# A change to a kernel

A Trainium2 kernel in Tile. Each change is traced through the code before it is run; then its result is given, and at the end why.

## The inputs

From the reference program:

~~~python
D_MODEL = 1024
BATCH = 1
SEQ = 128
DEPTH = 2
DEC_BATCH = 1
DEC_SEQ = 128
PAST_LEN = 128
GRID_W = 64
N_ATTN = 4
DH_ATTN = 64
W_ATTN = N_ATTN * 2 * DH_ATTN
N_FOUR = 4
DG_FOUR = 128
W_FOUR = N_FOUR * DG_FOUR
N_MLSTM = 4
DH_MLSTM = 128
W_MLSTM = N_MLSTM * DH_MLSTM
N_GATE = 4 * N_MLSTM
P_IN = 3 * W_ATTN + W_FOUR + 4 * W_MLSTM + N_GATE
SPLIT_AT = (W_ATTN, 2 * W_ATTN, 3 * W_ATTN, 3 * W_ATTN + W_FOUR,
            3 * W_ATTN + W_FOUR + W_MLSTM, 3 * W_ATTN + W_FOUR + 2 * W_MLSTM,
            3 * W_ATTN + W_FOUR + 3 * W_MLSTM, 3 * W_ATTN + W_FOUR + 4 * W_MLSTM)
N_BRANCH = 3
D_FF = 2816
N_MOD = 9
CHUNK = 64
Q_BLOCK = 128
ROPE_BASE = 10000.0
ROPE_AXIS_PAIRS = DH_ATTN // 4
ATTN_SCALE = DH_ATTN ** -0.5
MLSTM_K_SCALE = DH_MLSTM ** -0.5
EPS = 1e-6
kernel_name = 'hybrid_diffattn_fnet_mlstm_macaron_step'
~~~

The reference program's inputs, by name, type and shape:

~~~text
x_prompt: float32 [1, 128, 1024]
x_sample: float32 [1, 128, 1024]
cache_k: float32 [1, 2, 4, 128, 128]
cache_v: float32 [1, 2, 4, 128, 128]
state_C: float32 [1, 2, 2, 4, 128, 128]
state_n: float32 [1, 2, 2, 4, 128]
state_m: float32 [1, 2, 2, 4]
c: float32 [1, 1024]
c_ctx: float32 [1024]
w_ada: float32 [2, 1024, 9216]
b_ada: float32 [2, 9216]
g_norm: float32 [2, 3, 1024]
w_ffn1_in: float32 [2, 1024, 5632]
w_ffn1_out: float32 [2, 2816, 1024]
w_ffn2_in: float32 [2, 1024, 5632]
w_ffn2_out: float32 [2, 2816, 1024]
w_in: float32 [2, 1024, 4112]
b_mgate: float32 [2, 16]
attn_lambda: float32 [2, 4, 64]
g_attn_sub: float32 [2, 128]
g_mlstm: float32 [2, 128]
w_branch_gate: float32 [2, 1024, 3072]
w_br_attn: float32 [2, 512, 1024]
w_br_four: float32 [2, 512, 1024]
w_br_mlstm: float32 [2, 512, 1024]
w_out: float32 [2, 1024, 1024]
g_final: float32 [1024]
~~~

## The kernel

This version passes the check below. Parts that the changes do not touch are left out, as marked.

~~~python
from contextlib import ExitStack
import math
import numpy as np
import concourse.bass as bass
import concourse.tile as tile
from concourse import mybir
from concourse._compat import with_exitstack
F32 = mybir.dt.float32
F32R = mybir.dt.float32r
BF16 = mybir.dt.bfloat16
AF = mybir.ActivationFunctionType
ALU = mybir.AluOpType
AX = mybir.AxisListType
P = 128
D = 1024
KD = D // P
T = 128
DEPTH = 2
H = 4
DFF = 2816
NF = DFF // P
N_MOD = 9
EPS = 1e-6
GRID_W = 64
ROPE_BASE = 10000.0
NEG = -1e30
MK_SCALE = 128.0 ** -0.5
ATT_SCALE = 64.0 ** -0.5
N_RAW = 6
N_SPLIT = 6
N_BLK = 17
N_T2 = 8
BRANCHES = (1, 0, 2)
VERBOSE = False
# ... lines 35 to 80 left out
    def __init__(self, src, k, f):
        self.src, self.k, self.f = src, k, f
        self.shape = [P, k, f]
        self.tile = None
        self.left = 0
class Unit:
    def __init__(self, chunk, k0, k1, f0, f1, split=True):
        self.chunk, self.k0, self.k1, self.f0, self.f1 = chunk, k0, k1, f0, f1
        self.split = split
        self.hi = self.lo = None
        chunk.left += 1
    def raw(self):
        return self.chunk.tile[:, self.k0:self.k1, self.f0:self.f1]
class Step:
    def __init__(self, fn, units=(), pump=True, lanes=False, ahead=()):
        self.fn, self.units, self.pump, self.lanes = fn, list(units), pump, lanes
        self.ahead = list(ahead)
@with_exitstack
def trunk_kernel(ctx: ExitStack, tc: tile.TileContext, a: dict):
    nc = tc.nc
    PSUM = bass.MemoryType.PSUM
    const = ctx.enter_context(tc.tile_pool(name="const", bufs=1))
    rawp = ctx.enter_context(tc.tile_pool(name="raw", bufs=N_RAW))
    wp = ctx.enter_context(tc.tile_pool(name="wsplit", bufs=N_SPLIT))
    blkp = ctx.enter_context(tc.tile_pool(name="blk", bufs=N_BLK))
    tp = ctx.enter_context(tc.tile_pool(name="tmp", bufs=2))
    psp = ctx.enter_context(tc.tile_pool(name="ps", bufs=1, space=PSUM))
    ctx.enter_context(tc.manual_schedule())
    ve, ac, pe, po = nc.vector, nc.scalar, nc.tensor, nc.gpsimd
    def blk(shape, name, dt=F32):
        return blkp.tile(shape, dt, tag="blk", name=name)
    def tmp(shape, name, dt=F32, bufs=2):
        return tp.tile(shape, dt, tag=name, name=name, bufs=bufs)
    def t2(shape, name, dt=F32):
        return tp.tile(shape, dt, tag="t2", name=name, bufs=N_T2)
    def pm(shape):
        return psp.tile(shape, F32, tag="m", name="pm", bufs=3)
    def pd(shape):
        return psp.tile(shape, F32, tag="d", name="pd", bufs=1)
    def pa(shape):
        return psp.tile(shape, F32, tag="a", name="pa", bufs=2)
    def pb(shape):
        return psp.tile(shape, F32, tag="b", name="pb", bufs=2)
    cst = const.tile([P, C_MF], F32, name="cst")
# ... lines 125 to 127 left out
    bm = cst[0:36, C_BM:C_BM + 4]
    def mm(out, lhsT, rhs, start=True, stop=True):
        pe.matmul(out, lhsT, rhs, start=start, stop=stop)
    def mm3(out, sh, sl, mh, ml, start, stop):
        pe.matmul(out, sh, mh, start=start, stop=False)
        pe.matmul(out, sh, ml, start=False, stop=False)
        pe.matmul(out, sl, mh, start=False, stop=stop)
    def trans(out, in_, n=128):
        pe.transpose(out, in_, ident[:n, :n])
    def flat(t):
        return t.rearrange("p a b -> p (a b)")
    def hilo(src, hi, lo):
        ac.copy(hi, src)
        ve.tensor_sub(lo, src, hi.bitcast(F32))
    G = [slice(0, T), slice(T, 2 * T)]
    par = blk([P, 256], "par")
    xnat = [blk([P, D], f"xnat{g}") for g in range(2)]
    gb = const.tile([36, 3 * DEPTH], F32, name="gb")
    nc.sync.dma_start(out=par, in_=a["par"])
    nc.sync.dma_start(out=cst[:, 0:C_CS], in_=a["cst"][:, 0:C_CS])
    ac.dma_start(out=xnat[0], in_=a["x_prompt"][0])
    ac.dma_start(out=xnat[1], in_=a["x_sample"][0])
    ones = const.tile([P, P], F32, name="ones")
    po.memset(ones, 1.0)
    expo = const.tile([P, 8], F32, name="expo")
    po.memset(expo, -0.5)
    cTp = const.tile([P, KD, 32], F32, name="cTp")
    po.memset(cTp, 0.0)
    po.dma_start(out=gb, in_=a["gb"])
    xT = const.tile([P, KD, 2 * T], F32, name="xT")
    parT = [const.tile([P, 124], F32, name="parT0"), const.tile([P, 112], F32, name="parT1")]
    mods = {}
    for l in range(DEPTH):
        for m in range(N_MOD):
            mods[l, m] = const.tile([P, KD, 2], F32, name=f"mod{l}_{m}")
    gfin = parT[0][:, 96:104]
    gsub = const.tile([P, DEPTH], F32, name="gsub")
    lamn = const.tile([P, DEPTH], F32, name="lamn")
    identb = const.tile([P, P], BF16, name="identb")
    maskb = const.tile([P, 2, P], BF16, name="maskb")
# ... lines 168 to 170 left out
    late = []
    def add(fn, units=(), pump=True, ln=False, ahead=()):
        steps.append(Step(fn, units, pump, ln, ahead))
    def pump_lanes(which=(0, 1, 2)):
        moved = False
        for ln in [lanes[i] for i in which]:
            while ln:
                try:
                    next(ln[0])
                    moved = True
                    break
                except StopIteration:
                    ln.pop(0)
        return moved
    def mid():
        if run["lanes"]:
            pump_lanes((0,))
    def s_params():
        t0 = pa([P, 124])
        trans(t0, par[0:124, 0:128], 124)
        ac.activation(cTp[:, :, 0:2].rearrange("p k g -> p g k"),
                      t0[:, 108:124].rearrange("p (g k) -> p g k", g=2), AF.Silu)
        ve.tensor_copy(parT[0], t0)
        t1 = pa([P, 112])
        trans(t1, par[0:112, 128:256], 112)
        ve.tensor_copy(parT[1], t1)
    late_in = {}
    def s_loads():
        late_in["msk"] = t2([P, 2, P], "msk")
        late_in["lamp"] = t2([P, DEPTH, 4, 64], "lamp")
        po.dma_start(out=late_in["lamp"], in_=a["attn_lambda"].partition_broadcast(P))
        po.dma_start(out=cst[:, C_CS:C_MF], in_=a["cst"][:, C_CS:C_MF])
        po.dma_start(out=late_in["msk"], in_=a["cst"][:, C_MF:C_END].rearrange("p (d t) -> p d t", d=2))
    def s_params2():
        msk, lamp = late_in["msk"], late_in["lamp"]
        for l in range(DEPTH):
            lam_init = 0.8 - 0.6 * math.exp(-0.3 * l)
            ve.tensor_scalar(gsub[:, l:l + 1], parT[0][:, 104 + l:105 + l], 1.0 - lam_init, None,
                             op0=ALU.mult)
        ve.tensor_copy(identb, ident)
        ve.tensor_copy(maskb, msk)
        lpp = t2([P, DEPTH, 2, 64], "lpp")
        ve.tensor_mul(lpp, lamp[:, :, 0:4:2, :], lamp[:, :, 1:4:2, :])
        ls = tmp([P, DEPTH, 2], "ls", bufs=1)
        ve.reduce_sum(ls, lpp, axis=AX.X)
        le = tmp([P, DEPTH, 2], "le", bufs=1)
        ac.activation(le, ls, AF.Exp)
        ve.tensor_sub(lamn, le[:, :, 1], le[:, :, 0])
# ... lines 219 to 221 left out
    def x_in():
        for g in range(2):
            for k4 in range(2):
                t = pm([P, 4, P])
                for i in range(4):
                    trans(t[:, i, :], xnat[g][:, (4 * k4 + i) * P:(4 * k4 + i + 1) * P])
                (ve.tensor_copy if k4 else ac.copy)(xT[:, 4 * k4:4 * k4 + 4, G[g]], t)
    def mod_steps(l, m):
        st = {}
        out = []
        for j in range(4):
            ch = Chunk(a["w_ada"][l, j * 256:(j + 1) * 256, m * D:(m + 1) * D], 2, D)
            u = Unit(ch, 0, 2, 0, D, split=False)
            def fn(u=u, j=j):
                if j == 0:
                    st["ps"] = pd([P, 256])
                raw = u.raw()
                for e in range(2):
                    k = 2 * j + e
                    for q in range(4):
                        mm(st["ps"][32 * q:32 * q + 32, :], cTp[:, k, :],
                           raw[:, e, 256 * q:256 * q + 256], start=(k == 0), stop=(k == KD - 1))
                if j == 3:
                    st["ev"] = tmp([P, 256], "adaev", bufs=1)
                    ac.copy(st["ev"], st["ps"])
            out.append((fn, [u]))
        def post():
            sp_ = pd([P, 2, 8])
            for c in range(2):
                mm(sp_[:, c, :], st["ev"][:, c * P:(c + 1) * P], sel8)
            o = mods[l, m].rearrange("p (q c) g -> p c q g", c=2)
            bT = parT[l][:, m * KD:(m + 1) * KD].unsqueeze(2).to_broadcast([P, KD, 2])
            n = m // 3
            ve.tensor_copy(o, sp_.rearrange("p c (q g) -> p c q g", g=2))
            o = mods[l, m]
            ve.tensor_add(o, o, bT)
            if m % 3 == 1:
                gT = parT[l][:, 72 + n * KD:72 + (n + 1) * KD].unsqueeze(2).to_broadcast([P, KD, 2])
                ve.scalar_tensor_tensor(o, o, 1.0, gT, op0=ALU.add, op1=ALU.mult)
            elif m % 3 == 2 and m != 5:
                ve.tensor_scalar(o, o, 0.5, None, op0=ALU.mult)
        out.append((post, []))
        return out
    class Norm:
        def __init__(self, scale, shift):
            self.scale, self.shift = scale, shift
            self.y = self.sum = self.last = None
        def begin(self, early=True):
            if self.scale is None:
                self.y = [blk([P, 4, 256], f"y{i}") for i in range(2)]
            else:
                self.y = ()
                self.yh = [blk([P, 4, 258], f"yh{i}", F32R) for i in range(2)]
                self.yl = [blk([P, 4, 258], f"yl{i}", F32R) for i in range(2)]
                if early:
                    self.shifts()
        def square(self, k):
            if k == 0:
                self.sum = tmp([P, 256], "nsum", bufs=1)
                ac.activation(self.sum, xT[:, k, :], AF.Square)
                return
            sq = tmp([P, 256], "nsq")
            ac.activation(sq, xT[:, k, :], AF.Square)
            if k < KD - 1:
                po.tensor_add(self.sum, self.sum, sq)
            else:
                self.last = sq
        def block(self, k):
            if self.y is None:
                self.begin()
            i, r = k // 4, k % 4
            if self.scale is None:
                ve.tensor_scalar(self.y[i][:, r, :], xT[:, k, :], gfin[:, k:k + 1], None, op0=ALU.mult)
                return
            y = t2([P, 256], "y")
            ac.activation(y[:, G[0]], xT[:, k, G[0]], AF.Copy, scale=self.scale[:, k, 0:1])
            ve.tensor_scalar(y[:, G[1]], xT[:, k, G[1]], self.scale[:, k, 1:2], None, op0=ALU.mult)
            hilo(y, self.yh[i][:, r, 0:256], self.yl[i][:, r, 0:256])
        def shifts(self, k0=0, k1=KD):
            for i in range(2):
                ks = [k for k in range(k0, k1) if k // 4 == i]
                if ks:
                    r = slice(ks[0] % 4, ks[-1] % 4 + 1)
                    s = self.shift[:, ks[0]:ks[-1] + 1, :]
                    h = self.yh[i][:, r, 256:258]
                    ve.tensor_copy(h, s)
                    ve.tensor_sub(self.yl[i][:, r, 256:258], s, h.bitcast(F32))
        def yk(self, k):
            return self.yh[k // 4][:, k % 4, :], self.yl[k // 4][:, k % 4, :]
        def stats(self):
            ss = pb([P, 2])
            for g in range(2):
                mm(ss[:, g:g + 1], self.sum[:, G[g]], ones[:, 0:1], start=True, stop=False)
                mm(ss[:, g:g + 1], self.last[:, G[g]], ones[:, 0:1], start=False, stop=True)
            var = tmp([P, 2], "var")
            ve.tensor_scalar(var, ss, 1.0 / D, EPS, op0=ALU.mult, op1=ALU.add)
            self.rstd = tmp([P, 2], "rstd")
            po.tensor_tensor(self.rstd, var, expo[:, 0:2], op=ALU.pow)
        def spread(self):
            dg = tmp([P, 2, P], "dg", bufs=1)
            ve.tensor_scalar(dg[:, 0, :], ident, self.rstd[:, 0:1], None, op0=ALU.mult)
            ac.activation(dg[:, 1, :], ident, AF.Copy, scale=self.rstd[:, 1:2])
            bc = pb([P, 256])
            mm(bc, ones, flat(dg))
            self.bc = tmp([P, 256], "bcs", bufs=1)
            ac.copy(self.bc, bc)
        def apply(self):
            uh = [blk([P, 4, 256], f"uh{i}", F32R) for i in range(2)]
            ul = [blk([P, 4, 256], f"ul{i}", F32R) for i in range(2)]
            U.h, U.l = uh, ul
            vs = {}
            for k in range(KD + 1):
                if k < KD:
                    i, r = k // 4, k % 4
                    v = vs[k] = t2([P, 256], "v")
                    ve.tensor_mul(v, xT[:, k, :], self.bc)
                    for g in range(2):
                        ac.activation(v[:, G[g]], v[:, G[g]], AF.Identity, scale=self.scale[:, k, g:g + 1],
                                      bias=self.shift[:, k, g:g + 1])
                    ac.copy(uh[i][:, r, :], v)
                if k > 0:
                    i, r = (k - 1) // 4, (k - 1) % 4
                    ve.tensor_sub(ul[i][:, r, :], vs.pop(k - 1), uh[i][:, r, :].bitcast(F32))
    class U:
        h = l = None
    def uk(k):
        return U.h[k // 4][:, k % 4, :], U.l[k // 4][:, k % 4, :]
    def first_tiles():
        return [pm([P, 258]), pm([P, 258]), pa([P, 258]), pa([P, 258])]
    def first_k(norm, k, us, ps):
        xh, xl = norm.yk(k)
        for u, p_ in zip(us, ps):
            mm3(p_, u.hi[:, k, :], u.lo[:, k, :], xh, xl, k == 0, k == KD - 1)
    def first(norm, us, done):
        ps = first_tiles()
        for k in range(KD):
            first_k(norm, k, us, ps)
            if k == 1:
                norm.stats()
            if k == 3:
                norm.spread()
                pump_split()
        norm.apply()
        done(norm, ps)
    def scaled(norm, p_):
        c = tmp([P, 2], "fc", bufs=4)
        ve.tensor_copy(c, p_[:, 256:258])
        t = t2([P, 256], "ft")
        ve.tensor_mul(t, p_[:, 0:256], norm.bc)
        return t, c
    def b8_units(src, c0):
        ch = Chunk(src[:, c0:c0 + 256], 8, 256)
        return [Unit(ch, 0, 8, i * P, (i + 1) * P) for i in range(2)]
    def prod8(out, u, xk):
        hi, lo = u.hi, u.lo
        for k in range(8):
            xh, xl = xk(k)
            mm3(out, hi[:, k, :], lo[:, k, :], xh, xl, k == 0, k == 7)
            if k == 3:
                mid()
    def residual(k, ps, gate, norm):
        for g in range(2):
            ve.scalar_tensor_tensor(xT[:, k, G[g]], ps[:, G[g]], gate[:, k, g:g + 1], xT[:, k, G[g]],
                                    op0=ALU.mult, op1=ALU.add)
        def rest():
            norm.square(k)
            norm.block(k)
        late.append(rest)
    def ffn_units(l, which, jj):
        w = a[f"w_ffn{which}_in"][l]
        ua, ug = b8_units(w, 256 * jj), b8_units(w, DFF + 256 * jj)
        return [ua[0], ug[0], ua[1], ug[1]]
    def add_ffn(l, which, norm, norm_next, mods_, begun=None):
        w_out = a[f"w_ffn{which}_out"][l]
        gate = mods[l, 2 if which == 1 else 8]
        hT = {}
        def h_tiles(j):
            i = j // 4
            if i not in hT:
                n = min(4, NF - 4 * i)
                hT[i] = (blk([P, n, 256], f"hh{i}", F32R), blk([P, n, 256], f"hl{i}", F32R))
            return hT[i]
        def put(j, n, s):
            hh, hl = h_tiles(j)
            r = j % 4
            late.append(lambda: hilo(s, flat(hh[:, r:r + n, :]), flat(hl[:, r:r + n, :])))
        def first_done(norm, ps):
            for i in range(2):
                ta, ca = scaled(norm, ps[2 * i])
                tg, cg = scaled(norm, ps[2 * i + 1])
                for g in range(2):
                    ac.activation(ta[:, G[g]], ta[:, G[g]], AF.Silu, bias=ca[:, g:g + 1])
                    ve.scalar_tensor_tensor(ta[:, G[g]], tg[:, G[g]], cg[:, g:g + 1], ta[:, G[g]],
                                            op0=ALU.add, op1=ALU.mult)
                put(i, 1, ta)
        n_pair = NF // 2
        p0 = len(steps)
        for jj in range(n_pair):
            if jj == 4 and l == 0 and which == 1:
                add(s_params2)
            if jj == 0:
                if begun is not None:
                    begun(first_done)
                else:
                    us = ffn_units(l, which, 0)
                    add(lambda us=us: first(norm, us, first_done), us)
            else:
                us = ffn_units(l, which, jj)
                st = {}
                for n_, (nm, i) in enumerate((("a", 0), ("a", 1), ("g", 0), ("g", 1))):
                    def fn(nm=nm, u=us[2 * i + (nm == "g")], i=i, st=st, jj=jj):
                        if nm not in st:
                            st[nm] = pm([P, 512])
                        prod8(st[nm][:, i * 256:(i + 1) * 256], u, uk)
                        if i == 1:
                            if nm == "a":
                                st["s"] = t2([P, 512], "silu")
                                ac.activation(st["s"], st["a"], AF.Silu)
                            else:
                                ve.tensor_mul(st["s"], st["s"], st["g"])
                                put(2 * jj, 2, st["s"])
                    add(fn, [us[2 * i + (nm == "g")]])
        spread_into(p0 + 12, len(steps), mods_)
        ks = [(0, 8), (8, 16), (16, 22)]
        for mp in range(4):
            ps = [None, None]
            for k0, k1 in ks:
                ch = Chunk(w_out[k0 * P:k1 * P, mp * 256:(mp + 1) * 256], k1 - k0, 256)
                for i in range(2):
                    u = Unit(ch, 0, k1 - k0, i * P, (i + 1) * P)
                    m = 2 * mp + i
                    def fn(u=u, i=i, m=m, ps=ps, k0=k0, k1=k1):
                        if k0 == 0:
                            ps[i] = pm([P, 256])
                        for k in range(k0, k1):
                            hh, hl = hT[k // 4]
                            mm3(ps[i], u.hi[:, k - k0, :], u.lo[:, k - k0, :], hh[:, k % 4, :],
                                hl[:, k % 4, :], k == 0, k == NF - 1)
                        if k1 == NF:
                            residual(m, ps[i], gate, norm_next)
                    add(fn, [u], pump=not (m == KD - 1 and k1 == NF))
    def add_mixer(l, norm, norm_next, mods_):
        w_in = a["w_in"][l]
        M = {}
        def loads():
            M["zgw"] = tmp([P, KD, 16], "zgw", bufs=1)
            po.dma_start(out=M["zgw"], in_=w_in[:, 4096:4112].rearrange("(k p) f -> p k f", p=P))
        def loads2():
            gh, gl = M["gh"], M["gl"] = blk([P, KD, 100], "zgh", F32R), blk([P, KD, 100], "zgl", F32R)
            po.memset(gh.bitcast(F32), 0.0)
            po.memset(gl.bitcast(F32), 0.0)
            for gi, c0 in enumerate((0, 64, 32, 96)):
                s = M["zgw"][:, :, 4 * gi:4 * gi + 4]
                hi = gh[:, :, c0:c0 + 4]
                ve.tensor_copy(hi, s)
                ve.tensor_sub(gl[:, :, c0:c0 + 4], s, hi.bitcast(F32))
            M["ck"] = blk([P, 2, H, P], "ckv")
            po.dma_start(out=M["ck"][:, 0], in_=a["cache_k"][0, l].rearrange("h s d -> s h d"))
            po.dma_start(out=M["ck"][:, 1], in_=a["cache_v"][0, l].rearrange("h s d -> s h d"))
            M["C0"] = blk([P, 2, H, P], "C0")
            po.dma_start(out=M["C0"], in_=a["state_C"][0, l].rearrange("d h v k -> v d h k"))
        def q_done(norm, ps):
            q = blk([P, H, 256], "q")
            for h in range(H):
                t, c = scaled(norm, ps[h])
                ac.activation(q[:, h, G[0]], t[:, G[0]], AF.Identity, bias=c[:, 0:1])
                ve.tensor_scalar(q[:, h, G[1]], t[:, G[1]], c[:, 1:2], None, op0=ALU.add)
            M["q"] = q
        def bform(name, c0):
            us = b8_units(w_in, c0) + b8_units(w_in, c0 + 256)
            st = {}
            for h in range(H):
                def fn(h=h, u=us[h]):
                    if h == 0:
                        st[1] = blk([P, H, 256], name)
                    if h % 2 == 0:
                        st[0] = pm([P, 512])
                    prod8(st[0][:, (h % 2) * 256:(h % 2 + 1) * 256], u, uk)
                    if h % 2 == 1:
                        dst = flat(st[1][:, h - 1:h + 1, :])
                        if name == "mk":
                            ac.activation(dst, st[0], AF.Copy, scale=MK_SCALE)
                        else:
                            ac.copy(dst, st[0])
                    if h == H - 1:
                        M[name] = st[1]
                add(fn, [us[h]], ln=True)
        def aform(name, c0, dst_fn):
            ps = [None, None]
            st = {}
            for kc in range(2):
                ch = Chunk(w_in[kc * 512:(kc + 1) * 512, c0:c0 + 512], 4, 512)
                for i in range(2):
                    u = Unit(ch, 2 * i, 2 * i + 2, 0, 512)
                    def fn(u=u, k0=4 * kc + 2 * i):
                        if k0 == 0:
                            ps[0], ps[1] = pm([P, 512]), pm([P, 512])
                        for g in range(2):
                            for k in range(k0, k0 + 2):
                                xh, xl = uk(k)
                                wh, wl = u.hi[:, k - k0, :], u.lo[:, k - k0, :]
                                pe.matmul(ps[g], xh[:, G[g]], wh, start=(k == 0), stop=False)
                                pe.matmul(ps[g], xh[:, G[g]], wl, start=False, stop=False)
                                pe.matmul(ps[g], xl[:, G[g]], wh, start=False, stop=(k == 7))
                            if k0 == 6:
                                if g == 0:
                                    st["t"] = dst_fn()
                                t = st["t"]
                                if name == "mv":
                                    ac.copy(t[:, g, :, 0:128], ps[g].rearrange("p (h d) -> p h d", h=H))
                                else:
                                    ac.copy(t[:, g, :], ps[g])
                                if name == "v" and g == 0:
                                    po.dma_start(out=a["new_cache_v"][0, l].rearrange("h s d -> s h d"),
                                                 in_=t[:, 0, :].rearrange("p (h d) -> p h d", h=H))
                                if g == 1:
                                    M[name] = t
                            if g == 0:
                                mid()
                    add(fn, [u], ln=True)
        def v_tile():
            return blk([P, 2, 512], "v")
        def mv_tile():
            t = blk([P, 2, H, 129], "mv")
            po.memset(t[:, :, :, 128:129], 1.0)
            return t
# ... lines 548 to 560 left out
        def attn_lane():
# ... lines 562 to 572 left out
            def rope(t_, src, dst):
                r = t2([P, H, T], "rope")
                ve.tensor_mul(r, t_, sinb)
                ve.tensor_mul(dst, src, cosb)
                ve.tensor_add(dst, dst, r)
            t = pa([P, H, T])
            mm(t, perm, ql)
            yield
            rope(t, ql, ql)
            while "k" not in M:
                yield
            k = M["k"]
            t = pa([P, H, T])
            mm(t, perm, k[:, :, T:])
            yield
            rope(t, k[:, :, T:], kl[:, :, T:])
# ... lines 589 to 596 left out
            def scores(qh, kh, hs, nk):
                nh = len(hs)
                s1, s2 = pa([P, nh, nk]), pa([P, nh, nk])
                for i, h in enumerate(hs):
                    mm(s1[:, i, :], qh(h)[0:64, :], kh(h)[0:64, :])
                    mm(s2[:, i, :], qh(h)[64:128, :], kh(h)[64:128, :])
                return s1, s2
# ... lines 604 to 626 left out
            def tr4(src4):
                t_ = pa([P, 4, P])
                for i in range(4):
                    trans(t_[:, i, :], src4[i])
                return t_
            def ev4(t_):
                o_ = t2([P, 4, P], "pT")
                ac.copy(o_, t_)
                return o_
# ... lines 636 to 735 left out
        def gate_lane():
# ... lines 737 to 756 left out
            def view(t_, d, g):
                s = t_[32 * d:32 * d + 4, G[g]]
                return s if d == 0 else s[:, ::-1]
# ... lines 760 to 799 left out
            for g in range(2):
                M["w"][g] = blk([P, 2, H, T], f"w{g}")
                for d in range(2):
                    E = pb([P, H, T])
# ... lines 804 to 820 left out
        def mlstm_lane():
            while "mk" not in M:
                yield
            q, k, gT, w = M["mq"], M["mk"], M["gT"], M["w"]
            for g in range(2):
                S = pb([P, H, T])
                for h in range(H):
                    mm(S[:, h, :], k[:, h, G[g]], q[:, h, G[g]])
                yield
                for d in range(2):
# ... lines 831 to 838 left out
            for h in range(H):
                t = pb([P, 2, 129])
                mm(t, q[:, h, T:], M["c0t"][:, h])
                yield
                for d in range(2):
                    ac.activation(nB[:, d, h, :], t[:, d, :], AF.Copy,
                                  scale=gT[:, 4, 32 * d + h:32 * d + h + 1])
            while "mv" not in M:
                yield
            mv = M["mv"]
            for d in range(2):
# ... lines 850 to 854 left out
                for h in range(H):
                    mm(t[:, h, :], wv[:, h, :], kn[:, h, :])
                yield
                co = t2([P, H, P], "co")
# ... lines 859 to 861 left out
            for h in range(H):
                mm(t[:, :, h], kn[:, h, :], gT[:, 5, h:36:32])
            yield
            nn = tmp([P, 2 * H], "nn", bufs=1)
            ve.tensor_copy(nn, t.rearrange("p d h -> p (d h)"))
            yield
            t = pb([8, P])
            trans(t, nn)
            yield
            n8 = tmp([8, P], "n8", bufs=1)
            ve.tensor_copy(n8, t)
            po.dma_start(out=a["new_state_n"][0, l].rearrange("d h k -> (d h) k"), in_=n8)
            for g in range(2):
                ha = t2([P, H, P], "ha")
                def combine(t, d, j):
                    hs = slice(2 * j, 2 * j + 2)
                    src = t
                    if g == 1:
                        ve.tensor_add(nB[:, d, hs, :], nB[:, d, hs, :], t)
                        src = nB[:, d, hs, :]
                    dn = tmp([P, 2, 1], "dn")
                    c0 = 32 * d + 2 * j
                    em = gT[:, 2 + g, c0:c0 + 2].unsqueeze(2)
                    ve.scalar_tensor_tensor(dn, src[:, :, 128:129], -1.0, em, op0=ALU.mult, op1=ALU.max)
                    ve.tensor_tensor(dn, dn, src[:, :, 128:129], op=ALU.max)
                    ve.reciprocal(dn, dn)
                    db = dn.to_broadcast([P, 2, P])
                    if d == 0:
                        ve.tensor_mul(ha[:, hs, :], src[:, :, 0:128], db)
                    else:
                        hb = t2([P, 2, P], "hb")
                        ve.tensor_mul(hb, src[:, :, 0:128], db)
                        ve.tensor_add(ha[:, hs, :], ha[:, hs, :], hb)
                prev = None
                for d in range(2):
                    for j in range(2):
                        t = pb([P, 2, 129])
                        for i in range(2):
                            h = 2 * j + i
                            mm(t[:, i, :], w[g][:, d, h, :], mv[:, g, h, :])
                        if prev:
                            combine(*prev)
# ... lines 904 to 906 left out
                yield
                ss = tmp([P, H], "mss")
                junk = tmp([P, P], "junk", bufs=1)
                for h in range(H):
                    ac.activation(junk, ha[:, h, :], AF.Square, accum_out=ss[:, h:h + 1])
                yield
                ve.tensor_scalar(ss, ss, 1.0 / 128, EPS, op0=ALU.mult, op1=ALU.add)
                po.tensor_tensor(ss, ss, expo[:, 0:H], op=ALU.pow)
                yield
                ve.tensor_mul(ha, ha, ss.unsqueeze(2).to_broadcast([P, H, P]))
                yield
                t = pb([P, H, P])
                for h in range(H):
                    trans(t[:, h, :], ha[:, h, :])
                if g == 0:
                    M["bh2"] = blk([P, H, 256], "mh", F32R)
                    M["bl2"] = blk([P, H, 256], "ml", F32R)
                    while "zo" not in M:
                        yield
                    ac.activation(M["zo"], M["zo"], AF.Sigmoid)
                yield
                mo = t2([P, H, T], "mo")
                ve.scalar_tensor_tensor(mo, t, parT[0][:, 106 + l:107 + l], M["zo"][:, :, G[g]],
                                        op0=ALU.mult, op1=ALU.mult)
                yield
                bh, bl = M["bh2"], M["bl2"]
                ac.copy(bh[:, :, G[g]], mo)
                yield
                ve.tensor_sub(bl[:, :, G[g]], mo, bh[:, :, G[g]].bitcast(F32))
                M["ok2"] = g == 1
                yield
        us = b8_units(w_in, 0) + b8_units(w_in, 256)
        add(loads2)
        add(lambda: first(norm, us, q_done), us)
        add(gates)
        bform("k", 512)
        aform("v", 1024, v_tile)
        aform("zf", 1536, lambda: blk([P, 2, 512], "zfour"))
        bform("mq", 2048)
        bform("mk", 2560)
        aform("mv", 3072, mv_tile)
        bform("zo", 3584)
        p0 = len(steps) + 6
        mg = {}
        wb = {0: a["w_br_attn"][l], 1: a["w_br_four"][l], 2: a["w_br_mlstm"][l]}
        wg = a["w_branch_gate"][l]
        for bi, br in enumerate(BRANCHES):
            for mq in range(2):
                chb = Chunk(wb[br][:, mq * 512:mq * 512 + 512], 4, 512)
                sts = [{}, {}]
                for p in range(2):
                    ug = b8_units(wg, br * D + mq * 512 + p * 256)
                    for i in range(2):
                        def fn(i=i, u=ug[i], st=sts[p]):
                            if i == 0:
                                st["g"] = pm([P, 512])
                            prod8(st["g"][:, i * 256:(i + 1) * 256], u, uk)
                            if i == 1:
                                st["s"] = t2([P, 512], "sig")
                                ac.activation(st["s"], st["g"], AF.Sigmoid)
                        add(fn, [ug[i]], ln=True)
                if mq == 0:
                    def drain(br=br):
                        n = 0
                        while not M.get(f"ok{br}") and pump_lanes():
                            n += 1
                        if n and VERBOSE:
                            print("drain", l, br, n)
                    add(drain)
                for p in range(2):
                    def fb(u=Unit(chb, 0, 4, p * 256, p * 256 + 256), st=sts[p], p=p, mq=mq, bi=bi, br=br):
# ... lines 978 to 986 left out
                        r_ = 2 * p
                        if bi == 0 and r_ == 0:
                            mg[mq] = blk([P, 4, 256], f"mg{mq}")
                        dst = flat(mg[mq][:, r_:r_ + 2, :])
                        if bi == 0:
                            ve.tensor_mul(dst, st["s"], p_)
                        else:
                            ve.tensor_mul(st["s"], st["s"], p_)
                            late.append(lambda: ve.tensor_add(dst, dst, st["s"]))
                        if bi == 2:
                            if r_ == 0:
                                mg["h", mq] = blk([P, 4, 256], f"mgh{mq}", F32R)
                                mg["l", mq] = blk([P, 4, 256], f"mgl{mq}", F32R)
                            late.append(lambda: hilo(dst, flat(mg["h", mq][:, r_:r_ + 2, :]),
                                                     flat(mg["l", mq][:, r_:r_ + 2, :])))
                    add(fb, [fb.__defaults__[0]], ln=True)
        def mk_(k):
            return mg["h", k // 4][:, k % 4, :], mg["l", k // 4][:, k % 4, :]
        gate = mods[l, 5]
        for mp in range(4):
            us_ = b8_units(a["w_out"][l], mp * 256)
            for i in range(2):
                def fn(u=us_[i], m=2 * mp + i):
                    p_ = pm([P, 256])
                    prod8(p_, u, mk_)
                    residual(m, p_, gate, norm_next)
                add(fn, [us_[i]], pump=not (mp == 3 and i == 1))
        spread_into(p0, len(steps) - 8, mods_)
        return loads
    def spread_into(lo, hi, mods_):
        lst = [s for l, m in mods_ for s in mod_steps(l, m)]
        n = hi - lo
        for j in range(len(lst) - 1, -1, -1):
            fn, us = lst[j]
            steps.insert(lo + (j + 1) * n // (len(lst) + 1), Step(fn, us))
    norms = {}
    for l in range(DEPTH):
        for n in range(3):
            norms[l, n] = Norm(mods[l, 3 * n + 1], mods[l, 3 * n])
    norms[DEPTH, 0] = Norm(None, None)
    def begin(first_done):
        norm = norms[0, 0]
        us = ffn_units(0, 1, 0)
        w = a["w_ada"][0, :, 0:2 * D].rearrange("(k p) (m j f) -> j p m k f", p=P, m=2, f=P)
        st = {}
        add(s_params)
        def slice_(j, u):
            if j < KD:
                ps = pd([P, 256])
                raw = u.chunk.tile
                for e in range(2):
                    for q in range(4):
                        mm(ps[32 * q:32 * q + 32, :], cTp[:, 2 * q + e, :], raw[:, :, 2 * q + e, :],
                           start=(e == 0), stop=(e == 1))
                ev = t2([P, 2, P], "adaev0")
                ac.copy(flat(ev), ps)
            if j == 0:
                x_in()
                for k in range(KD):
                    norm.square(k)
                norm.begin(early=False)
                norm.stats()
            if j == 1:
                norm.spread()
            if j > 0 and j - 1 < KD:
                k = j - 1
                sp_ = pb([P, 2, 2])
                for m in range(2):
                    mm(sp_[:, m, :], st["ev"][:, m, :], sel)
                bt = parT[0]
                ve.tensor_scalar(mods[0, 0][:, k, :], sp_[:, 0, :], bt[:, k:k + 1], None, op0=ALU.add)
                ve.tensor_scalar(mods[0, 1][:, k, :], sp_[:, 1, :], bt[:, KD + k:KD + k + 1], 1.0,
                                 op0=ALU.add, op1=ALU.add)
                ve.tensor_scalar(mods[0, 1][:, k, :], mods[0, 1][:, k, :], bt[:, 72 + k:73 + k], None,
                                 op0=ALU.mult)
                norm.block(k)
                norm.shifts(k, k + 1)
            if j < KD:
                st["ev"] = ev
            if j > 1:
                k = j - 2
                if k == 0:
                    st["ps"] = first_tiles()
                    while us[3].hi is None:
                        split_one()
                first_k(norm, k, us, st["ps"])
        for j in range(KD + 2):
            if j < KD:
                ch = Chunk([w[j, :, 0], w[j, :, 1]], 2, KD * P)
                ch.shape = [P, 2, KD, P]
                u = Unit(ch, 0, 0, 0, 0, split=False)
                add(lambda j=j, u=u: slice_(j, u), [u], pump=False,
                    ahead=[x.chunk for x in us[2 * j - 2:2 * j:2]] if j in (1, 2) else ())
            elif j == KD:
                add(lambda j=j: slice_(j, None), pump=False)
            else:
                def last(j=j):
                    slice_(j, None)
                    norm.apply()
                    first_done(norm, st["ps"])
                add(last, us)
                add(s_loads)
    for l in range(DEPTH):
        if l == 0:
            add_ffn(0, 1, norms[0, 0], norms[0, 1], [(0, 4), (0, 2), (0, 3)], begin)
        else:
            add_ffn(l, 1, norms[l, 0], norms[l, 1], [])
        pos = len(steps)
        steps.insert(pos - 6, Step(add_mixer(l, norms[l, 1], norms[l, 2],
                                             [(l, 5), (l, 7), (l, 6), (l, 8)])))
        add_ffn(l, 2, norms[l, 2], norms[l + 1, 0],
                [(1, 1), (1, 0), (1, 2), (1, 4), (1, 3)] if l == 0 else [])
    def fin():
        nf = norms[DEPTH, 0]
        nf.stats()
        outs = ("y_prompt", "y_sample")
        for i in range(2):
            for g in range(2):
                t = (pa, pm)[g]([P, 4, P])
                for r in range(4):
                    trans(t[:, r, :], nf.y[i][:, r, G[g]])
                o = t2([P, 4, P], "yo")
                if g == 0:
                    ac.activation(o, t, AF.Copy, scale=nf.rstd[:, g:g + 1])
                else:
                    ve.tensor_scalar(o, t, nf.rstd[:, g:g + 1], None, op0=ALU.mult)
                nc.sync.dma_start(out=a[outs[g]][0, :, i * 512:(i + 1) * 512], in_=flat(o))
    add(fin)
    units, need = [], {}
    for s in steps:
        for c in s.ahead:
            need.setdefault(id(c), (len(units), c))
        for u in s.units:
            at = len(units) - N_SPLIT if u.split else len(units)
            need.setdefault(id(u.chunk), (at, u.chunk))
            if u.split:
                units.append(u)
    chunks = [c for _, c in sorted(need.values(), key=lambda x: x[0])]
    st = {"dma": 0, "raw": 0, "unit": 0, "live": 0}
    def pump_dma():
        while st["dma"] < len(chunks) and st["raw"] < N_RAW:
            c = chunks[st["dma"]]
            t = rawp.tile(c.shape, F32, tag="raw", name=f"raw{st['dma']}")
            if isinstance(c.src, list):
                for i, src in enumerate(c.src):
                    nc.sync.dma_start(out=t[:, i], in_=src)
            else:
                nc.sync.dma_start(out=t, in_=c.src.rearrange("(k p) f -> p k f", p=P))
            c.tile = t
            st["dma"] += 1
            st["raw"] += 1
    def used(u):
        u.chunk.left -= 1
        if u.chunk.left == 0:
            u.chunk.tile = None
            st["raw"] -= 1
            pump_dma()
    def split_one():
        u = units[st["unit"]]
        assert u.chunk.tile is not None
        sh = [P, u.k1 - u.k0, u.f1 - u.f0]
        u.hi = wp.tile(sh, F32R, tag="hi", name="whi")
        u.lo = wp.tile(sh, F32R, tag="lo", name="wlo")
        r = u.raw()
        ac.copy(u.hi, r)
        ve.tensor_sub(u.lo, r, u.hi.bitcast(F32))
        st["unit"] += 1
        st["live"] += 1
        used(u)
    def pump_split():
        while (st["unit"] < len(units) and st["live"] < N_SPLIT
               and units[st["unit"]].chunk.tile is not None):
            split_one()
    pump_dma()
    for s in steps:
        for u in s.units:
            assert u.split or u.chunk.tile is not None
            while u.split and u.hi is None:
                split_one()
        run["lanes"] = s.lanes
        s.fn()
        for u in s.units:
            if u.split:
                st["live"] -= 1
                u.hi = u.lo = None
            else:
                used(u)
        if s.pump:
            pump_split()
        for fn in late:
            fn()
        late.clear()
        if s.lanes:
            pump_lanes((1, 2))
    assert not any(lanes)
_INS = ["x_prompt", "x_sample", "cache_k", "cache_v", "state_C", "attn_lambda", "w_ada", "w_ffn1_in",
        "w_ffn1_out", "w_ffn2_in", "w_ffn2_out", "w_in", "w_branch_gate", "w_br_attn", "w_br_four",
        "w_br_mlstm", "w_out"]
_OUTS = [("y_prompt", (1, T, D)), ("y_sample", (1, T, D)),
# ... lines 1186 to 1188 left out
def _arrays(inputs):
    arrays = {n: np.ascontiguousarray(inputs[n]) for n in _INS}
    arrays["cst"] = _constants()
    arrays["par"], arrays["gb"] = _pack(inputs)
    return arrays
def kernel(**inputs):
    import concourse.bacc as bacc
    from concourse.bass_utils import run_bass_kernel_spmd
    nc = bacc.Bacc("TRN2", target_bir_lowering=False, num_devices=1)
    arrays = _arrays(inputs)
    a = {}
    for n, x in arrays.items():
        a[n] = nc.dram_tensor(n, x.shape, mybir.dt.from_np(x.dtype), kind="ExternalInput").ap()
    for n, shape in _OUTS:
        a[n] = nc.dram_tensor(n, shape, F32, kind="ExternalOutput").ap()
# ... lines 1204 to 1208 left out
~~~

## The check

Each version is built for the chip and then run in the instruction-level simulator with its race detector on. The run must end, and the outputs must be finite and agree with the reference within bounds. A version can fail by a data race, a semaphore race, a deadlock, NaN or inf, wrong values, a read of memory that it has not written, or a refusal by the build. The simulator fills memory that was never written with NaN and refuses most reads of bytes that still belong to an earlier tile. Tile gives a tile its slot at its first write; tiles of one tag take their slots in the order in which the code first writes them, while other ready work may be reordered; a deadlock over slots is found when the kernel is built.

## Change 1, to the kernel above

~~~diff
--- before.py
+++ after.py
@@ -317,12 +317,13 @@
             ve.tensor_scalar(var, ss, 1.0 / D, EPS, op0=ALU.mult, op1=ALU.add)
             self.rstd = tmp([P, 2], "rstd")
             po.tensor_tensor(self.rstd, var, expo[:, 0:2], op=ALU.pow)
-        def spread(self):
-            dg = tmp([P, 2, P], "dg", bufs=1)
+        def diag(self):
+            dg = self.dg = tmp([P, 2, P], "dg", bufs=1)
             ve.tensor_scalar(dg[:, 0, :], ident, self.rstd[:, 0:1], None, op0=ALU.mult)
             ac.activation(dg[:, 1, :], ident, AF.Copy, scale=self.rstd[:, 1:2])
+        def spread(self):
             bc = pb([P, 256])
-            mm(bc, ones, flat(dg))
+            mm(bc, ones, flat(self.dg))
             self.bc = tmp([P, 256], "bcs", bufs=1)
             ac.copy(self.bc, bc)
         def apply(self):
@@ -335,9 +336,10 @@
                     i, r = k // 4, k % 4
                     v = vs[k] = t2([P, 256], "v")
                     ve.tensor_mul(v, xT[:, k, :], self.bc)
-                    for g in range(2):
-                        ac.activation(v[:, G[g]], v[:, G[g]], AF.Identity, scale=self.scale[:, k, g:g + 1],
-                                      bias=self.shift[:, k, g:g + 1])
+                    ac.activation(v[:, G[0]], v[:, G[0]], AF.Identity, scale=self.scale[:, k, 0:1],
+                                  bias=self.shift[:, k, 0:1])
+                    ve.tensor_scalar(v[:, G[1]], v[:, G[1]], self.scale[:, k, 1:2], self.shift[:, k, 1:2],
+                                     op0=ALU.mult, op1=ALU.add)
                     ac.copy(uh[i][:, r, :], v)
                 if k > 0:
                     i, r = (k - 1) // 4, (k - 1) % 4
@@ -356,11 +358,13 @@
         ps = first_tiles()
         for k in range(KD):
             first_k(norm, k, us, ps)
-            if k == 1:
+            if k == 0:
                 norm.stats()
-            if k == 3:
+                split_one()
+            if k == 2:
+                norm.diag()
+                split_one()
                 norm.spread()
-                pump_split()
         norm.apply()
         done(norm, ps)
     def scaled(norm, p_):
@@ -459,7 +463,7 @@
                                 hl[:, k % 4, :], k == 0, k == NF - 1)
                         if k1 == NF:
                             residual(m, ps[i], gate, norm_next)
-                    add(fn, [u], pump=not (m == KD - 1 and k1 == NF))
+                    add(fn, [u], pump=not (mp == 3 and k1 == NF))
     def add_mixer(l, norm, norm_next, mods_):
         w_in = a["w_in"][l]
         M = {}
@@ -1010,7 +1014,7 @@
                     p_ = pm([P, 256])
                     prod8(p_, u, mk_)
                     residual(m, p_, gate, norm_next)
-                add(fn, [us_[i]], pump=not (mp == 3 and i == 1))
+                add(fn, [us_[i]], pump=mp < 3)
         spread_into(p0, len(steps) - 8, mods_)
         return loads
     def spread_into(lo, hi, mods_):
@@ -1029,7 +1033,7 @@
         us = ffn_units(0, 1, 0)
         w = a["w_ada"][0, :, 0:2 * D].rearrange("(k p) (m j f) -> j p m k f", p=P, m=2, f=P)
         st = {}
-        add(s_params)
+        add(s_params, pump=False)
         def slice_(j, u):
             if j < KD:
                 ps = pd([P, 256])
@@ -1047,6 +1051,7 @@
                 norm.begin(early=False)
                 norm.stats()
             if j == 1:
+                norm.diag()
                 norm.spread()
             if j > 0 and j - 1 < KD:
                 k = j - 1
@@ -1076,7 +1081,7 @@
                 ch.shape = [P, 2, KD, P]
                 u = Unit(ch, 0, 0, 0, 0, split=False)
                 add(lambda j=j, u=u: slice_(j, u), [u], pump=False,
-                    ahead=[x.chunk for x in us[2 * j - 2:2 * j:2]] if j in (1, 2) else ())
+                    ahead=[us[j - 1].chunk] if j in (1, 2) else ())
             elif j == KD:
                 add(lambda j=j: slice_(j, None), pump=False)
             else:
@@ -1117,7 +1122,7 @@
         for c in s.ahead:
             need.setdefault(id(c), (len(units), c))
         for u in s.units:
-            at = len(units) - N_SPLIT if u.split else len(units)
+            at = max(0, len(units) - N_SPLIT) if u.split else len(units)
             need.setdefault(id(u.chunk), (at, u.chunk))
             if u.split:
                 units.append(u)
~~~

### Trace

1. The hunks in order.
   - `spread` is cut into `diag` (writes `dg`, tag "dg", bufs=1, kept as `self.dg`) and `spread` (one matmul into a `pb` bank, copied to "bcs").
   - `apply`: the half G[1] of `v` moves from ACT to a VectorE `tensor_scalar` with two pointer scalars.
   - `first`: `stats` moves to k==0 and `diag`/`spread` to k==2. The guarded `pump_split()` is replaced by two bare `split_one()` calls, which take "hi"/"lo" slots of `wp` (N_SPLIT = 6).
   - `add_ffn` output and mixer output: the last two steps do not pump, where before only the last did not.
   - `begin`: `s_params` does not pump; `diag` is called before `spread` at j==1; `ahead` becomes `[us[j - 1].chunk]`.
   - Chunk order: negative `at` values are clamped to 0.

2. Is `self.dg` written before it is read? In `first`, `norm.diag()` at k==2 comes before `norm.spread()` in the same trip. In `slice_`, j==1 has `norm.diag()` then `norm.spread()`. Both halves are written, `dg[:, 0, :]` by VectorE and `dg[:, 1, :]` by ACT. `self.rstd` comes from `stats` at k==0 (or at j==0 in `slice_`). These reads have their writers.

3. Is the new `tensor_scalar` legal? `v` is F32 in SBUF, and `self.scale[:, k, 1:2]` and `self.shift[:, k, 1:2]` are [P, 1] slices of F32 `mods` tiles. The Trainium skill (VectorE: DVE Perf Modes) asks that two [P, 1] scalars in one instruction share a dtype, and they do. The value is v*scale+shift, as `AF.Identity` gave. The in-place operand covers exactly the same bytes. The later `ac.copy(uh...)` reads both halves through Tile's dependencies. Closed.

4. Does the new load order starve `begin`? us is [ua0, ug0, ua1, ug1], so `us[0].chunk` is the a-chunk and `us[1].chunk` the g-chunk. All early chunks now have `at` = 0, and the sort is stable on insertion order: ada0, a-chunk, ada1, g-chunk, ada2, ada3 fill the six raw slots.
   - Slice 0 uses ada0 and `used(u)` loads ada4; slice 1 uses ada1 and loads ada5.
   - Slice 2 reaches `while us[3].hi is None: split_one()`. Both the a- and the g-chunk have tiles, so four splits run, live = 4, and the freed raw slots load further chunks.
   - Slice 7 finds ada7 loaded. No assertion is hit there.
   With `s_params` not pumping, nothing splits before slice 2, which harms nothing.

5. The bare `split_one()` needs a count of live units on entry to each `first`. `pump_split` tests `st["live"] < N_SPLIT`; `split_one` tests only `u.chunk.tile is not None`. Two calls therefore fit only if live is 4 on entry.

6. Entry from the mixer output to FFN2. A pumped step leaves live = 6. The two mp==3 steps each take one off without pumping: 6, 5, 4. The next step added by `add_ffn(l, 2, ...)` is `first` itself, since `begun` is None, and its four units are those four live ones. The split at k==0 gives 5 and at k==2 gives 6. `spread_into(p0, len(steps) - 8, mods_)` places nothing between. This entry closes on the slot count. FFN2 of layer 0 to FFN1 of layer 1 is likewise direct: the two mp==3, k1==NF steps leave 4, then `first`.

7. Entry from FFN1 to the mixer. The last two output steps again leave live = 4, the four q units. The mixer, however, begins with:
   `add(loads2)`
   `add(lambda: first(norm, us, q_done), us)`
   Only `loads` is moved, by `steps.insert(pos - 6, ...)`; `loads2` stays between the last output step and `first`. Its `add` has the default `pump=True`, so after `s.fn()` the loop runs `pump_split()`.

8. Can that pump find a chunk? The q units come from two chunks, both wholly split, so `used` has freed them and called `pump_dma`. The next chunks in order are the two of `bform("k", 512)`, then those of v and zf. The ada chunks of this mixer are placed from `p0 = len(steps) + 6` after `zo`, far later. So six raw tiles exist and the first k chunk has one. `pump_split` splits its two units: live = 6, holding q0, q1, q2, q3, k0, k1. All six "hi" and all six "lo" slots are live when `first` begins. In the earlier version the guarded `pump_split()` then did nothing.

9. Now `first` by hand. k=0: four `mm3` groups, `norm.stats()`, then `split_one()` on the third k unit. Its chunk has a tile, so the assertion passes, and live becomes 7. `u.hi` is a seventh tile of tag "hi", first written by `ac.copy(u.hi, r)`. No slot is free until one of the six is released. The oldest, q0, is read by `u.hi[:, k, :]` for every k up to 7. The k0 and k1 units are read only in later steps. So the ACT copy must wait for TensorE's k=7 matmuls.

10. Could ACT run on past it? The kernel enters `tc.manual_schedule()`, taken here to keep each engine's written order. Behind the blocked copy on ACT stands `ac.activation(dg[:, 1, :], ...)` of `diag` at k==2. `spread` then issues `mm(bc, ones, flat(self.dg))` on TensorE, which needs that half of `dg`. That matmul is ahead of the k=3..7 matmuls in TensorE's order, and the Trainium skill (TensorE: Matmul & The Clock Gate) says matmuls start and complete in program order.
   The ring: the copy waits for q0's k=7 matmuls, these stand behind the bc matmul, that waits for `dg`, and `dg` stands behind the copy.

11. Is there an escape? A second `split_one()` at k==2, an eighth tile, also comes before `spread`, so its ACT copy and VectorE subtract are stuck as well. If the scheduler were free to move `diag` ahead of the copy, the ring would open. That rests on `manual_schedule` not fixing the order, which the printed lines do not suggest. In the earlier order, `spread` had no split in front of it.

12. Remaining places. `pb` has two slots; `ss` and `bc` are short-lived, read by `var` and `self.bc`. Parts of `gates`, the lanes and `mod_steps` are left out, but none of them runs between `loads2` and `first`. Space growth is nil.

13. Weighing: the arithmetic, the order and the loads all close. The slot count in the mixer's `first` does not: 4 live, 6 after `loads2`, 7 at k==0 with six slots, and the release lies behind work that depends on the blocked engine. This occurs in layer 0 already. The forecast is a deadlock over the "hi" slots, most likely found at build.

Verdict before the run: it deadlocks (chance of passing: 7 in 100).

### Result

The version deadlocked.

~~~text
DeadlockException: Deadlock detected!
Tile whi_2839 (needed by I-2841, InstTensorCopy from kernel.py::1156) is waiting for a slot of tag 'hi' of pool 'wsplit' (bufs=6); all of that tag's slots are held by whi_2639, whi_2668, whi_2698, whi_2726, whi_2804, whi_2808.
Tile raw63_2874 (needed by I-2875, InstDMACopy from kernel.py::1139) is waiting for a slot of tag 'raw' of pool 'raw' (bufs=6); all of that tag's slots are held by raw57_2486, raw58_2544, raw59_2602, raw60_2672, raw61_2730, raw62_2812.
If the tiles on a line above must be live at the same time, raise bufs= for their tag or give some of them another tag.
  line 1209, in kernel: with tile.TileContext(nc) as tc:
~~~

## Trying a fix

Steps 7 to 9 found it: whi_2639 to whi_2726 are the four q units, whi_2804 and whi_2808 the k units split after `loads2`, and whi_2839 the bare split at k==0. raw63_2874 is secondary: raw57_2486 likely feeds the two blocked splits. `loads2` must not pump; the other entries have live = 4.

~~~diff
--- before.py
+++ after.py
@@ -941,5 +941,5 @@
                 yield
         us = b8_units(w_in, 0) + b8_units(w_in, 256)
-        add(loads2)
+        add(loads2, pump=False)
         add(lambda: first(norm, us, q_done), us)
         add(gates)
~~~

Without that pump the mixer's `first` starts with live = 4, so its two splits give 5 and 6 and their slots come from output units whose matmuls are already issued. The next chunk still has a raw tile, so the assertion should hold. No tile is added. The remaining risk is a later fault that the build never reached, in a left-out lane or in the second layer; the other direct entries count out, which favours a pass. Chance of passing: 90 in 100.

The patched version passed the check.

The run confirms that with `add(loads2, pump=False)` the version builds and passes, though it was not run on a chip. The patch cures the fault: both planned splits stay, as the fifth and sixth live units. It gives up the two k splits before `first`, which now come inside it. The bare `split_one()` calls still lack the count test, so a pumping step put between the last output step and any `first` would bring the overflow back if the next chunk has its raw tile.

## Why change 1 failed

The rule comes from the code and the message: tag "hi" has `N_SPLIT` = 6 slots, and a seventh tile must wait for a release. `pump_split()` tests `st["live"]`; `split_one()` does not. Before the change `first` called the guarded form, so a pump after `loads2` could fill all six slots without harm.

On a chip. The build stops while the instructions are being ordered, so no program exists and nothing reaches a chip.

The trace in hindsight. The cause was reached correctly. Steps 7 to 9 decided it, and the message shows six holders and one waiter.

One remark is false: step 12 counts `mod_steps` among the parts left out, but it is printed whole. It did not bear on the verdict.

Step 10 took `manual_schedule()` to keep the written order, and step 11 left an escape open if it did not. The deadlock is consistent with the ring and settles that no escape served.

To carry over. When a guarded slot-filling call becomes an unconditional one, count the live tiles at every entry to the changed function, including default-pumping steps in between such as `add(loads2)`. Then check whether the release of every tile that holds a slot lies behind work queued after the new tile's first write.
